# A change to a kernel

A Trainium2 kernel in raw Bass. Each change is traced through the code before it is run; then its result is given, and at the end why.

## The inputs

From the reference program:

~~~python
D_MODEL = 1024
BATCH = 1
SEQ = 256
DEPTH = 2
DEC_BATCH = 1
DEC_SEQ = 64
PAST_LEN = 512
CHUNK = 64
QBLOCK = 128
HEAD_DIM = 64
GROUP_WIDTH = D_MODEL // 4
N_GH = GROUP_WIDTH // HEAD_DIM
RMS_EPS = 1e-6
ROPE_THETA = 10000.0
LRU_WIDTH = GROUP_WIDTH
LRU_BLOCKS = N_GH
LRU_BLOCK = LRU_WIDTH // LRU_BLOCKS
CONV_W = 4
LRU_C = 8.0
MLA_HEADS = N_GH
MLA_Q_RANK = GROUP_WIDTH
MLA_KV_RANK = GROUP_WIDTH // 2
MLA_NOPE = HEAD_DIM
MLA_ROPE = HEAD_DIM // 2
MLA_V = HEAD_DIM
RET_HEADS = N_GH
RET_DK = HEAD_DIM
RET_DV = HEAD_DIM
MLSTM_HEADS = N_GH
MLSTM_DK = HEAD_DIM
MLSTM_DV = HEAD_DIM
FFN_HIDDEN = -(-8 * D_MODEL // (3 * 256)) * 256
IN_SIZES = (LRU_WIDTH, LRU_WIDTH,
            MLA_Q_RANK, MLA_KV_RANK, MLA_ROPE,
            RET_HEADS * RET_DK, RET_HEADS * RET_DK, RET_HEADS * RET_DV, RET_HEADS * RET_DV,
            MLSTM_HEADS * MLSTM_DK, MLSTM_HEADS * MLSTM_DK, MLSTM_HEADS * MLSTM_DV, MLSTM_HEADS * MLSTM_DV,
            2 * MLSTM_HEADS)
~~~

The reference program's inputs, by name, type and shape:

~~~text
x_prompt: float32 [1, 256, 1024]
x_sample: float32 [1, 64, 1024]
cache_mla_ckv: float32 [2, 1, 512, 128]
cache_mla_krope: float32 [2, 1, 512, 32]
state_lru_h: float32 [2, 1, 256]
state_lru_conv: float32 [2, 1, 3, 256]
state_ret: float32 [2, 1, 4, 64, 64]
state_mlstm_C: float32 [2, 1, 4, 64, 64]
state_mlstm_n: float32 [2, 1, 4, 64]
state_mlstm_m: float32 [2, 1, 4]
norm_mix: float32 [2, 1024]
w_in: float32 [2, 1024, 2984]
lru_conv_w: float32 [2, 4, 256]
lru_conv_b: float32 [2, 256]
lru_wa: float32 [2, 4, 64, 64]
lru_ba: float32 [2, 256]
lru_wx: float32 [2, 4, 64, 64]
lru_bx: float32 [2, 256]
lru_lambda: float32 [2, 256]
mla_q_norm: float32 [2, 256]
mla_wq_b: float32 [2, 256, 384]
mla_qn_norm: float32 [2, 64]
mla_qr_norm: float32 [2, 32]
mla_kv_norm: float32 [2, 128]
mla_kr_norm: float32 [2, 32]
mla_wkv_b: float32 [2, 128, 512]
mla_kn_norm: float32 [2, 64]
mlstm_b_if: float32 [2, 8]
out_norm: float32 [2, 1024]
w_out: float32 [2, 1024, 1024]
norm_ffn: float32 [2, 1024]
w_gu: float32 [2, 1024, 5632]
w_down: float32 [2, 2816, 1024]
~~~

## The kernel

This version passes the check below. Parts that the changes do not touch are left out, as marked.

~~~python
from contextlib import ExitStack
import numpy as np
import concourse.bass as bass
from concourse import mybir
ALU = mybir.AluOpType
ACT = mybir.ActivationFunctionType
AX = mybir.AxisListType
F32 = mybir.dt.float32
P = 128
D = 1024
KT = D // P
SEQ, DEC, PAST = 256, 64, 512
DEPTH = 2
T = SEQ + DEC
TP = 384
NT = TP // P
G = 256
H, HD = 4, 64
# ... lines 19 to 25 left out
AW = SEQ + DEC + CONV - 1
# ... lines 27 to 31 left out
PAST_TILES = (3, 5, 6, 4)
# ... lines 33 to 49 left out
def constants():
    parts, at, n = [], {}, 0
    def put(name, a):
        nonlocal n
        full = np.zeros((P, a.shape[1]), np.float32)
        full[:a.shape[0]] = a
        at[name] = (n, a.shape[1])
        parts.append(full)
        n += a.shape[1]
    i = np.arange(P)
    put("ident", np.eye(P))
    put("ones", np.ones((P, P)))
    put("headmean", (i[:, None] // HD == i[None, :] // HD) / HD)
    pos = np.concatenate([np.arange(SEQ), PAST + np.arange(DEC), np.zeros(TP - T)]).astype(np.float32)
# ... lines 64 to 77 left out
    put("cross", np.concatenate([np.exp((np.arange(DEC)[None, :] + 1.0) * lg[row_head(p)][:, None])
# ... lines 79 to 83 left out
    return np.concatenate(parts, 1).astype(np.float32), at
NCONST = constants()[0].shape[1]
ROWS = {}
_n = 0
for _name, _k in (("norm_mix", DEPTH * KT), ("norm_ffn", DEPTH * KT), ("out_norm", DEPTH * KT),
                  ("conv_w", DEPTH * CONV * 2), ("conv_b", DEPTH * 2), ("ba", DEPTH * 2), ("bx", DEPTH * 2),
                  ("lam", DEPTH * 2), ("q_norm", DEPTH * 2), ("h0", DEPTH * 2), ("conv0", DEPTH * 3 * 2),
                  ("qn", DEPTH), ("kn", DEPTH), ("b_i", DEPTH), ("b_f", DEPTH)):
    ROWS[_name] = _n
    _n += _k
NROWS = _n
NGAIN = DEPTH * KT
def layer_uses():
    u = [("cpT", (2,)), ("ms1", (3,))]
    u += [(f"kv{i}", (i + 1,)) for i in range(3, KTILES)]
    dense = [0]
    def d(*names):
# ... lines 101 to 107 stand in the diff
    d("mq0", "mq1", "mk0", "mk1")
    u += [(f"kv{i}", (4 + i,)) for i in range(3)]
    u += [("rT", (3,)), ("gx", (2,)), ("mkt", (6, 7))]
    for h in range(H):
        u += [(f"ds{h}", (2 + h % 2,)), (f"do{h}", (6 + h % 2,))]
    d("rq0", "rq1", "rk0", "rk1")
    fill = [("rv1",), ("rvt0", "lx0", "rvt1"), ("lx1",), ("rg0",)]
# ... lines 115 to 117 left out
    for h in range(H):
# ... lines 119 to 122 left out
        d(*fill[h])
# ... lines 124 to 142 left out
def weight_chunks():
    c = [("ql", "w_in", C_QL, 256), ("kvr", "w_in", C_KV, 168), ("mo", "w_in", C_MO, 256),
# ... lines 145 to 154 left out
LAST_USE = {"kvr": "kvr", "ql": "ql1", "mo": "mo1", "mv": "mv1", "mq": "mq1", "mk": "mk1", "rq": "rq1",
# ... lines 156 to 159 left out
def build(nc, I, O):
    with ExitStack() as ctx:
        def sb(name, shape):
            return ctx.enter_context(nc.sbuf_tensor(name, shape, F32))
        sems = {}
        def sem(name):
            if name not in sems:
                sems[name] = ctx.enter_context(nc.semaphore(name))
            return sems[name]
        ring = sb("ring", [P, SLOTS, SLOT])
        cst = sb("cst", [P, NCONST])
        _, cat = constants()
        def C(name, rows=P):
            a, n = cat[name]
            return cst[0:rows, a:a + n]
        ident = C("ident")
        xT = sb("xT", [P, KT, T])
        hT = sb("hT", [P, KT, TP])
        mixT = sb("mixT", [P, KT, T])
        rstd = sb("rstd", [P, T])
        cols = sb("cols", [P, NROWS])
        bcn = sb("bcn", [P, DEPTH, KVR + 2 * ROPE])
        gq = sb("gq", [P, DEPTH])
        c8 = sb("c8", [P, DEPTH * 2])
        c16 = sb("c16", [P, DEPTH * 2])
        lamt = sb("lamt", [P, 4, DEPTH * 2])
        wqb = sb("wqb", [P, 2, H * QD])
        wkvb = sb("wkvb", [P, H * 2 * HD])
        wa = sb("wa", [P, DEPTH, 2, P])
        wx = sb("wx", [P, DEPTH, 2, P])
        pckv = sb("pckv", [P, 4, KVR])
        pkr = sb("pkr", [P, DEPTH, 4, ROPE])
        ct = sb("ct", [P, DEPTH, H, HD + 1])
        csn = sb("csn", [HD + 1, DEPTH, H, HD])
        s0c = sb("s0c", [P, DEPTH, 2, HD])
        s0n = sb("s0n", [HD, DEPTH, H, HD])
        m0 = sb("m0", [H, DEPTH])
        eps_c = sb("eps_c", [P, 1])
        one_c = sb("one_c", [P, 1])
        AR = 10624
        arena = sb("arena", [P, AR])
# ... lines 201 to 224 left out
        qlT = view(bstart, 2 * TP).rearrange("p (k n) -> p k n", k=2)
        qls = view(bstart + 2 * TP, 2 * TP).rearrange("p (k n) -> p k n", k=2)
# ... lines 227 to 229 left out
        qT = view(bstart + 896, TP)
# ... lines 231 to 248 left out
        work = sb("work", [P, WORK])
        wk = 0
        def part(*shape):
            nonlocal wk
            n = int(np.prod(shape))
            wk += n
            assert wk <= WORK, wk
            names = " ".join("abc"[:len(shape)])
            return work[:, wk - n:wk].rearrange(f"p ({names}) -> p {names}", **dict(zip("abc", shape)))
        qh = part(H, T)
        kf = part(2, TP)
# ... lines 260 to 266 left out
        wt = part(2, 576)
        vw = part(2, NT, HD + 1)
        qg = part(H, P)
# ... lines 270 to 275 left out
        xgm = mixT
# ... lines 277 to 279 left out
        rows = gate[0:NROWS, 0, 0:P]
        cin = ytm[:, :, :, :].rearrange("p t h e -> p (t h e)")[:, 0:DEPTH * 256].rearrange("p (l k a d) -> p l k a d", l=DEPTH, k=2, a=2)
        yst = sb("yst", [P, 6, NT * H])
        sst = sb("sst", [HD + 1, 2, 2, HD])
# ... lines 284 to 290 stand in the diff
        r2 = sb("r2", [H, T])
        r3 = sb("r3", [H, DEC + H])
        nm = sb("nm", [H, TP])
        ctm = sb("ctm", [P, NT, H])
        em = sb("em", [P, NT, H])
        glb = sb("glb", [P, H + 2 * DEC])
        ps = ctx.enter_context(nc.psum_tensor("ps", [P, 8, 512], F32))
        flat = ps[:, :, :].rearrange("p b n -> p (b n)")
        def col(name, i, rows_=P):
            return cols[0:rows_, ROWS[name] + i:ROWS[name] + i + 1]
        uses = layer_uses()
        banks = dict(uses)
# ... lines 303 to 308 left out
        before = {}
# ... lines 310 to 316 left out
        def wait_filled(eng, use, l):
            k = banks[use][0]
            eng.wait_ge(filled[k], l * nfill[k] + order[use])
        def claim(pe, use, l):
            for prev in before[use]:
                if prev is not None:
                    k = banks[prev][0]
                    pe.wait_ge(read[k], l * nfill[k] + order[prev])
                elif l > 0:
                    for k in {banks[last[b_]][0] for b_ in banks[use]}:
                        pe.wait_ge(read[k], l * nfill[k])
                else:
                    top = max(banks[use])
                    pe.wait_ge(sem("x_turned"), top + 1)
                    if 0 in banks[use]:
                        pe.wait_ge(sem("cols_ready"), 1)
        def bank(use, a, n, rows_=P):
            base = banks[use][0] * 512
            return flat[0:rows_, base + a:base + a + n]
        made = {}
        per = {}
        def need(eng, name, l, n, k=None):
            assert per.setdefault(name, n) == n, name
            eng.wait_ge(sem(name), l * n + (n if k is None else k))
        def stepper(eng, chain):
            def step(ins, name=None, bank_read=None):
                if bank_read is not None:
                    use, l = bank_read
                    k = banks[use][0]
                    ins.then_inc(read[k], 1)
                    eng.wait_ge(read[k], l * nfill[k] + order[use])
                    return
                k = name or chain
                made[k] = made.get(k, 0) + 1
                ins.then_inc(sem(k), 1)
                eng.wait_ge(sem(k), made[k])
            return step
        def now_read(eng, use):
            eng.sem_inc(read[banks[use][0]], 1)
# ... lines 356 to 358 left out
        def wait_bank_read(eng, use, l):
            k = banks[use][0]
# ... lines 361 to 363 left out
                wait_filled(eng, LAST_USE[name], l)
            else:
                q, r = int(name[1]), int(name[3])
                eng.wait_ge(sem("y_used"), l * 2 * NQ + 2 * q + r + 1)
# ... lines 368 to 375 stand in the diff
        row("conv_w", DEPTH * CONV * 2, I["lru_conv_w"].rearrange("l j (k p) -> (l j k) p", p=P))
        row("conv_b", DEPTH * 2, I["lru_conv_b"].rearrange("l (k p) -> (l k) p", p=P))
        row("ba", DEPTH * 2, I["lru_ba"].rearrange("l (k p) -> (l k) p", p=P))
        row("bx", DEPTH * 2, I["lru_bx"].rearrange("l (k p) -> (l k) p", p=P))
        row("lam", DEPTH * 2, I["lru_lambda"].rearrange("l (k p) -> (l k) p", p=P))
        row("q_norm", DEPTH * 2, I["mla_q_norm"].rearrange("l (k p) -> (l k) p", p=P))
        row("h0", DEPTH * 2, I["state_lru_h"].rearrange("l b (k p) -> (l b k) p", p=P))
        row("conv0", DEPTH * 6, I["state_lru_conv"].rearrange("l b j (k p) -> (l b j k) p", p=P))
# ... lines 384 to 390 stand in the diff
        SMALL.append((bcn[:, :, KVR + ROPE:], I["mla_qr_norm"].partition_broadcast(P)))
        SMALL.append((m0[:, :], I["state_mlstm_m"].rearrange("l b h -> (b h) l")))
        for l in range(DEPTH):
            SMALL.append((pkr[:, l], I["cache_mla_krope"][l, 0].rearrange("(a p) c -> p a c", p=P)))
            SMALL.append((csn[0:HD, l], I["state_mlstm_C"][l, 0].rearrange("h e d -> e h d")))
            SMALL.append((csn[HD:HD + 1, l], I["state_mlstm_n"][l]))
            SMALL.append((s0n[:, l], I["state_ret"][l, 0].rearrange("h d e -> d h e")))
# ... lines 398 to 402 left out
            for a in range(2):
                rs = slice(a * HD, (a + 1) * HD)
                SMALL.append((s0c[rs, l], s0v[a]))
                CIN.append((cin[rs, l, :, a, :], cv[a]))
                SMALL.append((ct[rs, l, a::2, HD], nv[a]))
                SMALL.append((wa[rs, l, :, rs], wav[a]))
                SMALL.append((wx[rs, l, :, rs], wxv[a]))
        NTABLES = 16 * (len(SMALL[5::2]) + 1)
        @block.sync
        def _(sp):
            for e in range(2):
                half = slice(e * D // 2, (e + 1) * D // 2)
                sp.dma_start(xtm[:, 1, half], I["x_prompt"][0, P:2 * P, half]).then_inc(sem(f"x_loaded{e}"), 16)
                sp.dma_start(xtm[0:DEC, 2, half], I["x_sample"][0, :, half]).then_inc(sem(f"x_loaded{e}"), 16)
            def load_rows(some):
                sp.wait_ge(sem("cleared_small"), 1)
                for dst, src in some:
                    sp.dma_start(dst, src, allow_slow_non_contiguous=True).then_inc(sem("rows_loaded"), 16)
            def load_small(some):
                sp.wait_ge(sem("cleared_small"), 5)
                for dst, src in some:
                    sp.dma_start(dst, src, allow_slow_non_contiguous=True).then_inc(sem("small_loaded"), 16)
            for l in range(DEPTH):
# ... lines 426 to 429 left out
                for i, (name, which, c0, n) in enumerate(CHUNKS):
# ... lines 431 to 433 left out
                    if g == SLOTS:
                        load_small(SMALL[4::2])
# ... lines 436 to 440 left out
                    if which == "w_gu":
# ... lines 442 to 444 left out
                    elif which == "w_down":
# ... lines 446 to 450 left out
                    elif name == "kvr":
# ... lines 452 to 455 left out
                    else:
                        src = w_in if which == "w_in" else w_out
                        dst = slot[:, 0:KT * n].rearrange("p (k n) -> p k n", k=KT)
                        for q in range(2):
                            sp.dma_start(dst[:, 4 * q:4 * q + 4, :],
                                         src[:, 4 * q:4 * q + 4, c0:c0 + n]).then_inc(loaded, 16)
            ndone = 0
            for n, (a, e) in enumerate(((0, 512), (512, 768), (896, 1024), (768, 896))):
# ... lines 464 to 466 left out
                if n < 2:
                    sp.wait_ge(sem("y_out_s"), n + 1)
                    sp.dma_start(O["ys"][0, :, a:e], yout[0:DEC, 2, a:e]).then_inc(sem("y_written"), 16)
# ... lines 470 to 484 left out
        def _(pool):
# ... lines 486 to 506 left out
            def out(dst, src):
                nout[0] += 1
                pool.dma_start(dst, src, allow_slow_non_contiguous=True).then_inc(sem("out_done"), 16)
# ... lines 510 to 517 left out
            for l in range(DEPTH):
                if l == 0:
# ... lines 520 to 523 left out
                    wait_chunk(pool, "ql", 0)
# ... lines 525 to 557 left out
                def rotate(n):
# ... lines 559 to 571 left out
                    else:
                        step(nc.gpsimd.tensor_tensor(kf[:, p, 0:T], raws[n], t2, ALU.add), "rk_ready")
# ... lines 574 to 608 left out
                if l + 1 < DEPTH:
                    wait_filled(pool, f"yc{NQ - 1}", l)
                    for t, val in ((qh[HD:P, 0::2, :], 0.0), (qh[0:HD, 1::2, :], 0.0), (kf[:, :, T:TP], 0.0),
                                   (wt[:, :, T:576], 0.0), (qg[:, :, DEC:P], 0.0), (vaug[:, :, :, HD:HD + 1], 1.0)):
# ... lines 613 to 615 left out
        def _(pe):
            mm = nc.tensor.matmul
            def fill(ins, use):
                ins.then_inc(filled[banks[use][0]], 1)
            pe.wait_ge(sem("set_up"), 1)
            for _ in range(WARM):
                mm(ps[:, 7, 0:P], dmx[:, 0:P], dmx[:, 0:P], start=True, stop=True)
            pe.wait_ge(sem("x_cleared"), 1)
            def turn_x(ks):
                pe.wait_ge(sem(f"x_loaded{ks[0] // (KT // 2)}"), 64 if ks[0] == 0 else 48)
                for k in ks:
                    for t in range(NT):
                        ins = nc.tensor.transpose(ps[:, k, t * P:(t + 1) * P], xtm[:, t, k * P:(k + 1) * P], ident)
# ... lines 629 to 632 left out
            claim(pe, "ms1", 0)
            for n, k in enumerate((0, 2, 4, 5, 6, 7)):
                if n == 4:
                    pe.wait_ge(sem("gain_rows"), 16)
                    nc.tensor.transpose(ps[:, 0, 0:NGAIN], rows[0:NGAIN, :], ident[0:NGAIN, 0:NGAIN]).then_inc(
                        sem("rows_turned"), 1)
# ... lines 639 to 643 left out
            fill(ins, "ms1")
            def norm_sum(use, l):
                claim(pe, use, l)
# ... lines 647 to 652 left out
                fill(ins, use)
            def feature(use, l, name, c, m, right=hT, ks=range(KT)):
                if ks[0] == 0:
                    claim(pe, use, l)
                    wait_chunk(pe, name, l)
# ... lines 658 to 664 stand in the diff
            def value_tiles(which, l, p):
                u = f"{which}t{p}"
                claim(pe, u, l)
                need(pe, "v_raw", l, 4, (0 if which == "mv" else 2) + p + 1)
                if which == "rv":
                    need(pe, "wt_pad", l, 1)
                for t in range(NT):
                    ins = nc.tensor.transpose(bank(u, t * P, P), wt[:, p, t * P:(t + 1) * P], ident)
                fill(ins, u)
            def key_tiles(use, l, ready, n):
                claim(pe, use, l)
                need(pe, ready, l, n)
                for t in range(NT):
                    for p in range(2):
                        ins = nc.tensor.transpose(bank(use, t * G + p * P, P), kf[:, p, t * P:(t + 1) * P], ident)
                fill(ins, use)
            def causal_scores(use, l, h):
                claim(pe, use, l)
                q, k = qh[:, h, :], kf[:, h // 2, :]
                mm(bank(use, 0, 256), k[:, 0:128], q[:, 0:256], start=True, stop=True)
                mm(bank(use, 256, 128), k[:, 128:256], q[:, 128:256], start=True, stop=True)
                fill(mm(bank(use, 448, 64), k[:, 256:384], q[:, 256:320], start=True, stop=True), use)
            def head_out(use, l, h, wready, e, state, cross, mlstm):
                claim(pe, use, l)
                need(pe, wready, l, H, h + 1)
                w = wt[:, h % 2, :]
# ... lines 691 to 696 left out
                for s, tiles in enumerate(((0, 1), (2,))):
                    for t in tiles:
# ... lines 699 to 701 left out
                        ins = mm(bank(use, 200 + 64 * s, 64, e), a, b_, start=(t == tiles[0]), stop=(t == tiles[-1]))
                fill(ins, use)
            def turn_out(use, l, src, ready):
                claim(pe, use, l)
                need(pe, ready, l, 1)
                for p in range(2):
                    for t in range(NT):
                        ins = nc.tensor.transpose(
                            bank(use, p * 512 + t * P, P),
                            src[:, t, 2 * p:2 * p + 2, :].rearrange("q a e -> q (a e)"), ident)
                fill(ins, use)
            def past_latents(l):
                claim(pe, "cpT", l)
                pe.wait_ge(sem("latents_loaded"), 48 + 80 * l)
                for a in range(4):
                    ins = nc.tensor.transpose(bank("cpT", a * P, P), pckv[:, a, :], ident)
                fill(ins, "cpT")
            for l in range(DEPTH):
                def latents_out(tiles):
                    for i in tiles:
                        claim(pe, f"kv{i}", l)
                        lat = pastT[:, (i - 3) * P:(i - 2) * P] if i >= 3 else ckvT[:, i * P:(i + 1) * P]
                        fill(mm(bank(f"kv{i}", 0, 512), lat, wkvb[:, :], start=True, stop=True), f"kv{i}")
# ... lines 725 to 733 stand in the diff
                    feature("ql0", l, "ql", 0, P, xgm)
                feature("ql1", l, "ql", P, P, xgm, range(0, 6))
                if l == 0:
                    past_latents(0)
                feature("ql1", l, "ql", P, P, xgm, range(6, KT))
                if l == 0:
                    pe.wait_ge(sem("rows_loaded"), 16 * len(ROWLOADS))
                    pe.wait_ge(sem("x_turned"), KT)
                    nc.tensor.transpose(ps[:, 7, 0:NROWS], rows[:, :], ident[0:NROWS, 0:NROWS]).then_inc(
# ... lines 743 to 749 stand in the diff
                wait_chunk(pe, "kvr", l)
                w = chunk("kvr", l, 168)
                for t in range(NT):
                    for k in range(KT):
                        ins = mm(bank("kvr", t * 168, 168), hT[:, k, t * P:(t + 1) * P], w[:, k, :],
                                 start=(k == 0), stop=(k == KT - 1))
                fill(ins, "kvr")
                for p in range(2):
                    feature(f"mo{p}", l, "mo", p * P, P)
                if l == 0:
                    pe.wait_ge(sem("cin_loaded"), 16 * len(CIN))
                    wait_bank_read(pe, "ms1", l)
                    for ll in range(DEPTH):
                        for p in range(2):
# ... lines 764 to 775 stand in the diff
                need(pe, "ckv_new", l, 1)
                for t in range(NT):
                    ins = nc.tensor.transpose(bank("cnT", t * P, P), ckvn[:, t, :], ident)
                fill(ins, "cnT")
                claim(pe, "qms", l)
# ... lines 781 to 783 left out
                fill(ins, "qms")
                for p in range(2):
                    value_tiles("mv", l, p)
                for t in range(NT):
                    claim(pe, f"qt{t}", l)
# ... lines 789 to 791 left out
                    fill(ins, f"qt{t}")
                if l == 0:
                    pe.wait_ge(sem("small_loaded"), 16 * len(SMALL[4::2]))
                    pe.wait_ge(sem("tables_loaded"), NTABLES)
                    pe.wait_ge(sem("consts_loaded"), 16 * 5)
                for p in range(2):
                    feature(f"mq{p}", l, "mq", p * P, P)
                for p in range(2):
                    feature(f"mk{p}", l, "mk", p * P, P)
                need(pe, "ckvT", l, 1)
                latents_out(range(3))
                claim(pe, "rT", l)
# ... lines 804 to 806 left out
                for n, src in enumerate((r1, nm)):
                    for t in range(NT):
                        ins = nc.tensor.transpose(bank("rT", (n * NT + t) * H, H), src[:, t * P:(t + 1) * P],
                                                  ident[0:H, 0:H])
                fill(ins, "rT")
                claim(pe, "gx", l)
                mm(bank("gx", 0, H), C("ones", H), r3[:, DEC:DEC + H], start=True, stop=True)
                for p in range(2):
                    ins = mm(bank("gx", H + p * DEC, DEC), C("pairrow", H)[:, p * P:(p + 1) * P], r3[:, 0:DEC],
                             start=True, stop=True)
                fill(ins, "gx")
                feature("rq0", l, "rq", 0, P)
# ... lines 819 to 822 left out
                def turn_keys(h, what="kq"):
                    if "k" in what:
                        u = f"bk{h}"
                        claim(pe, u, l)
                        need(pe, "kb_ready", l, 1)
                        for i in range(KTILES):
                            ins = nc.tensor.transpose(bank(u, i * P, P, QD), kb[:, i, h, :], ident)
                        fill(ins, u)
                    if "q" in what:
                        u = f"bq{h}"
                        claim(pe, u, l)
                        need(pe, "q_ready", l, 1)
                        for t in range(NT):
                            ins = nc.tensor.transpose(bank(u, t * P, P, QD), qtm[:, t, h, :], ident)
                        fill(ins, u)
                def value_part(p, ks):
                    u = f"rv{p}"
                    if ks[0] == 0:
                        claim(pe, u, l)
# ... lines 842 to 846 left out
                    if ks[-1] == KT - 1:
                        fill(ins, u)
                d_scores(0)
                for h in range(H):
                    if h + 1 < H:
                        u, name, p = (("rq1", "rq", 1), ("rk0", "rk", 0), ("rk1", "rk", 1))[h]
                        feature(u, l, name, p * P, P)
# ... lines 854 to 861 left out
                    head_out(f"do{h}", l, h, "w_d", HD + 1, ct[:, l, h, :], qg[:, h, :], True)
# ... lines 863 to 970 left out
                def product(use, l, i, p, right, opens, closes):
                    w, n = quarters(MIX_CHUNKS[i], l)
                    at = {1: 0, 2: 2, 6: 1, 5: 0, 7: 1, 3: 0, 4: 1}[p]
# ... lines 974 to 1046 left out
                for q in range(NQ):
# ... lines 1048 to 1052 left out
                    for u in (ya, yb, yc):
                        claim(pe, u, l)
                    for r in range(3):
# ... lines 1056 to 1070 left out
                        if closes:
                            fill(ins, ya)
                        product(yb, l, i, 5, a_sum(0), opens, closes)
                        ins = product(yb, l, i, 7, a_sum(None), opens, closes)
                        if closes:
                            fill(ins, yb)
                        product(yc, l, i, 3, raw_a(1, 1), opens, closes)
                        ins = product(yc, l, i, 4, a_sum(2), opens, closes)
                        if closes:
                            fill(ins, yc)
# ... lines 1081 to 1092 left out
            def tail_product(r):
                w, n = quarters(f"y{NQ - 1}_{r}", DEPTH - 1)
                for k in range(n):
                    ins = mm(ps[:, 7, 0:HT], w[:, k, 1, 0, :], aT[:, 2 * (4 * r + k) + 1, 0:HT],
# ... lines 1097 to 1110 left out
        def _(act):
# ... lines 1112 to 1118 left out
            for dst, src in ROWLOADS[1::2]:
                act.dma_start(dst, src, allow_slow_non_contiguous=True).then_inc(sem("rows_loaded"), 16)
            act.preload_act_table_set("natural_log_exp_and_others")
            act.wait_ge(sem("set_up"), 3)
            def rsqrt_(l, dst, src, n, rows_=P, name=None, use=None, tmp=None):
                tmp = dst if tmp is None else tmp
                step(A(tmp, src, ACT.Ln, scale=1.0 / n, bias=eps_c[0:rows_, :]), bank_read=(use, l) if use else None)
                step(A(dst, tmp, ACT.Exp, scale=-0.5), name)
            def sigmoid(x, ones, name):
                step(A(x, x, ACT.Exp, scale=-1.0))
                step(A(x, x, ACT.Ln, bias=ones))
                step(A(x, x, ACT.Exp, scale=-1.0), name)
            def squares(l, which, tiles=range(KT)):
                for k in tiles:
                    if which == 0 and l == 0:
                        act.wait_ge(sem("x_turned"), k + 1)
                    elif which == 0:
                        need(act, "x_new", l - 1, 2 * KT, KT + k + 1)
# ... lines 1137 to 1147 stand in the diff
            def past_copy(l):
                wait_filled(act, "cpT", l)
                step(A(pastT, bank("cpT", 0, 512), ACT.Copy), "past_T")
                now_read(act, "cpT")
            for l in range(DEPTH):
                if l == 0:
# ... lines 1154 to 1160 stand in the diff
                        wait_filled(act, u, l)
                        kv = bank(u, 0, 512).rearrange("p (h e) -> p h e", h=H)
                        step(A(vb[:, i, :, :], kv[:, :, HD:], ACT.Copy), "vb_ready")
                        if n0 + n > 0:
                            need(act, "k_ms", l, KTILES, n0 + n)
                        step(A(ksq[:, :, :], kv[:, :, 0:HD], ACT.Square), "k_squared")
                def latent_squares(p):
                    need(act, "qlat_raw", l, 2, p + 1)
                    step(A(qls[:, p, 0:T], qls[:, p, 0:T], ACT.Square), "qlat_sq")
                need(act, "arena_b", l, 1)
                if l > 0:
                    key_stats(PAST_TILES[0:2], 0)
                latent_squares(0)
                if l > 0:
                    key_stats(PAST_TILES[2:], 2)
                if l == 0:
                    past_copy(0)
                latent_squares(1)
                if l == 0:
                    key_stats(PAST_TILES, 0)
                need(act, "kvr_gif_args", l, 2, 1)
                step(A(small[:, 0:NT], small[:, 8:8 + NT], ACT.Ln, scale=1.0 / KVR, bias=eps_c[:, :]))
# ... lines 1183 to 1189 stand in the diff
                if l == 0:
                    act.wait_ge(sem("lam"), 1)
                    A(lamt[:, 1, :], lamt[:, 0, :], ACT.Exp, scale=-1.0).then_inc(sem("lam_exp"), 1)
                def value_raw(u, p):
                    wait_filled(act, u, l)
                    step(A(wt[:, p, 0:T], bank(u, 0, T), ACT.Copy), "v_raw")
                    now_read(act, u)
                def value_copy(which, grp, p):
                    u = f"{which}t{p}"
                    wait_filled(act, u, l)
                    step(A(vaug[:, :, 2 * p:2 * p + 2, 0:HD],
                           bank(u, 0, NT * P).rearrange("p (t h e) -> p t h e", t=NT, h=2), ACT.Copy), f"vaug_{grp}")
# ... lines 1202 to 1205 left out
                step(A(ckvT[:, 0:3 * P], bank("cnT", 0, 3 * P), ACT.Copy), "ckvT")
# ... lines 1207 to 1215 left out
                step(A(small[:, 20:32], small[:, 44:56], ACT.Ln, scale=1.0 / HD, bias=eps_c[:, :]))
                step(A(small[:, 32:44], small[:, 56:68], ACT.Ln, scale=1.0 / ROPE, bias=eps_c[:, :]))
                step(A(small[:, 20:44], small[:, 20:44], ACT.Exp, scale=-0.5), "q_stats")
                for p in range(2):
                    wait_filled(act, f"mk{p}", l)
                    step(A(kf[:, p, 0:T], bank(f"mk{p}", 0, T), ACT.Copy, scale=0.125), "mk_ready")
# ... lines 1222 to 1228 left out
                step(A(ctm[:, :, :].rearrange("p t h -> p (t h)"), bank("rT", 0, 12), ACT.Copy))
                step(A(em[:, :, :].rearrange("p t h -> p (t h)"), bank("rT", 12, 12), ACT.Exp), bank_read=("rT", l))
                wait_filled(act, "gx", l)
                step(A(glb[:, :], bank("gx", 0, H + 2 * DEC), ACT.Exp), "glb")
                now_read(act, "gx")
                wait_filled(act, "mkt", l)
                step(A(ktm[:, :, :].rearrange("p t n -> p (t n)"), bank("mkt", 0, NT * G), ACT.Copy), "ktm_d")
                now_read(act, "mkt")
                def raw_copy(n):
                    u = ("rq0", "rq1", "rk0", "rk1")[n]
                    wait_filled(act, u, l)
                    step(A(raws[n], bank(u, 0, T), ACT.Copy, scale=1.0 if n < 2 else 0.125), "raw_c")
# ... lines 1241 to 1250 left out
                def keys_copy(h):
# ... lines 1252 to 1254 left out
                    step(A(kT[0:QD, :], bank(f"bk{h}", 0, KTILES * P, QD), ACT.Copy), "kT")
# ... lines 1256 to 1266 left out
                def probs_copy(h):
# ... lines 1268 to 1271 left out
                    step(A(pT[:, 0:384], bank(u, 0, 384), ACT.Copy))
                    step(A(pT[0:64, 384:512], bank(u, 384, 128, 64), ACT.Copy))
                    step(A(pT[:, 512:1024], bank(u, 512, 512), ACT.Copy), "pT")
                    now_read(act, u)
                def conv_input(k):
                    step(A(xpad[:, k, 259:262], cols[:, ROWS["conv0"] + l * 6 + k:ROWS["conv0"] + l * 6 + k + 5:2], ACT.Copy))
# ... lines 1278 to 1281 left out
                def gelu_input(k):
                    wait_filled(act, f"lg{k}", l)
                    step(A(lg[:, k, 0:SEQ], bank(f"lg{k}", 0, SEQ), ACT.Copy))
                    step(A(lg[:, k, AS:AW], bank(f"lg{k}", SEQ, DEC), ACT.Copy), "lg")
# ... lines 1286 to 1310 left out
                step(A(ktm[:, :, :].rearrange("p t n -> p (t n)"), bank("rkt", 0, NT * G), ACT.Copy), "ktm_c")
# ... lines 1312 to 1323 left out
                for t in range(2):
                    step(A(aa[:, t, :], ri[:, 0, t, :], ACT.Exp, scale=c8[:, 2 * l + t:2 * l + t + 1]))
# ... lines 1326 to 1329 left out
                step(A(fl(aw), fl(aw), ACT.Exp, scale=0.5), "au")
# ... lines 1331 to 1343 left out
                def gate_silu(j):
# ... lines 1345 to 1347 left out
                    step(A(ps[:, 6 + j % 2, 0:T], cb[:, j % 2, 0:T], ACT.Silu), "silu")
                for j in range(1, FT):
                    wait_filled(act, f"fa{j}", l)
                    step(A(p1c[:, j % 2, :], bank(f"fa{j}", 0, HT), ACT.Copy), "p1_copied")
# ... lines 1352 to 1354 left out
                for q in range(NQ):
                    if l == DEPTH - 1 and q == NQ - 1:
                        for t in range(2):
                            act.wait_ge(sem("y_turned"), t + 1)
                            step(A(yout[:, t, 0:512], ps[:, 6 + t, :], ACT.Copy), "y_out")
                        act.wait_ge(sem("y_turned"), 3)
                        step(A(yout[0:DEC, 2, 0:512], ps[0:DEC, 0, :], ACT.Copy), "y_out_s")
                        act.wait_ge(sem("y_turned"), 5)
                        step(A(yout[:, 0:2, 512:768], ps[:, 1, :].rearrange("p (t n) -> p t n", t=2), ACT.Copy), "y_out")
                        act.wait_ge(sem("y_turned"), 6)
                        step(A(yout[0:DEC, 2, 512:768], ps[0:DEC, 2, 0:256], ACT.Copy), "y_out_s")
                    if l + 1 < DEPTH and q == NQ - 1:
                        past_copy(l + 1)
                    wait_filled(act, f"ya{q}", l)
# ... lines 1369 to 1374 stand in the diff
            step(A(yout[:, 0:2, 896:1024], ps[:, 1, 0:256].rearrange("p (t n) -> p t n", t=2), ACT.Copy), "y_out")
            act.dma_start(O["ys"][0, :, 768:1024], yout[0:DEC, 2, 768:1024]).then_inc(sem("y_written"), 16)
        @block.vector
        def _(dve):
            step = stepper(dve, "dve_chain")
            v = nc.vector
            step(v.memset(dmx[:, 0:P], 0.0), "set_up")
            step(v.memset(eps_c[:, :], EPS), "set_up")
# ... lines 1383 to 1389 stand in the diff
            step(v.memset(ybm[DEC:P, 2, :, :], 0.0))
            for k in range(KT):
                dve.wait_ge(sem("pre_filled"), k + 1)
                step(v.tensor_copy(xT[:, k, :], ps[:, k, 0:T]), "x_turned")
            def normalise(l, gain):
                need(dve, "rstd", l, 2, 1)
                for k in range(KT):
                    step(v.scalar_tensor_tensor(out=hT[:, k, 0:T], in0=xT[:, k, :], scalar=col(gain, l * KT + k),
# ... lines 1398 to 1419 left out
            def group_out(l, use, k0, gated_):
                wait_filled(dve, use, l)
                for p in range(2):
                    gain = col("out_norm", l * KT + k0 + p)
# ... lines 1424 to 1433 left out
            def lam_tables():
                lam = cols[:, ROWS["lam"]:ROWS["lam"] + DEPTH * 2]
                step(v.scalar_tensor_tensor(out=lamt[:, 0, :], in0=lam, scalar=-1.0, in1=lam, op0=ALU.mult, op1=ALU.max), "lam")
                step(v.memset(gq[:, :], SCALE))
                step(v.scalar_tensor_tensor(out=gq[0:HD, :], in0=cols[0:HD, ROWS["qn"]:ROWS["qn"] + DEPTH], scalar=SCALE,
                                            in1=cols[0:HD, ROWS["kn"]:ROWS["kn"] + DEPTH], op0=ALU.mult, op1=ALU.mult))
# ... lines 1440 to 1454 left out
            def state_tables():
                dve.wait_ge(sem("rows_turned"), 3)
                step(v.tensor_copy(ct[:, :, :, 0:HD], ps[:, 3, :].rearrange("p (l h d) -> p l h d", l=DEPTH, h=H)), "ct_ready")
            for l in range(DEPTH):
                if l == 0:
# ... lines 1460 to 1469 stand in the diff
                    for n, i in enumerate(tiles):
                        need(dve, "k_squared", l, KTILES, n0 + n + 1)
                        step(v.tensor_copy(kb[:, i, :, 0:HD],
                                           bank(f"kv{i}", 0, 512).rearrange("p (h e) -> p h e", h=H)[:, :, 0:HD]),
                             bank_read=(f"kv{i}", l))
                        step(v.tensor_reduce(small[:, 72 + 4 * i:76 + 4 * i], ksq[:, :, :], AX.X, ALU.add), "k_ms")
                def query_latents(p):
                    wait_filled(dve, f"ql{p}", l)
                    step(v.tensor_tensor(qls[:, p, 0:T], bank(f"ql{p}", 0, T), rstd[:, :], ALU.mult), "qlat_raw")
                    step(v.scalar_tensor_tensor(out=qlT[:, p, 0:T], in0=bank(f"ql{p}", 0, T), scalar=col("q_norm", 2 * l + p),
                                                in1=rstd[:, :], op0=ALU.mult, op1=ALU.mult))
                    now_read(dve, f"ql{p}")
                def latent_sum():
                    step(v.memset(qlT[:, :, T:TP], 0.0), "qlat")
# ... lines 1484 to 1495 stand in the diff
                if l == 0:
                    key_copies(PAST_TILES, 0)
# ... lines 1498 to 1504 stand in the diff
                step(v.tensor_tensor(sc[:, :, 0:KVR], ckvn[:, :, :], ckvn[:, :, :], ALU.mult))
                step(v.tensor_tensor(sc[:, :, KVR:KVR + ROPE], krn[:, :, :], krn[:, :, :], ALU.mult))
                step(v.tensor_reduce(small[:, 8:11], sc[:, :, 0:KVR], AX.X, ALU.add))
# ... lines 1508 to 1513 left out
                step(v.tensor_tensor(ckvn[:, :, :], ckvn[:, :, :],
                                     bcn[:, l, 0:KVR].unsqueeze(1).broadcast_to([P, NT, KVR]), ALU.mult), "ckv_new")
                for p in range(2):
# ... lines 1517 to 1526 stand in the diff
                                     small[:, 3:6].unsqueeze(2).broadcast_to([P, NT, ROPE]), ALU.mult))
                step(v.tensor_tensor(krn[:, :, :], krn[:, :, :],
                                     bcn[:, l, KVR:KVR + ROPE].unsqueeze(1).broadcast_to([P, NT, ROPE]), ALU.mult))
# ... lines 1530 to 1540 left out
                step(v.scalar_tensor_tensor(out=lfr[:, :], in0=gff[:, :], scalar=0.0, in1=lfr[:, :],
                                            op0=ALU.min, op1=ALU.subtract))
                need(dve, "qlat_rstd", l, 1)
                for t in range(NT):
                    wait_filled(dve, f"qt{t}", l)
                    step(v.tensor_scalar(qtm[:, t, :, :].rearrange("p h e -> p (h e)"), bank(f"qt{t}", 0, H * QD),
                                         small[:, 16 + t:17 + t], None, ALU.mult), bank_read=(f"qt{t}", l))
                now_made(dve, "q_copied")
                one = C("ones", H)[:, 0:1]
                for a, e, init in ((0, SEQ, 0.0), (SEQ, T, m0[:, l:l + 1])):
                    step(v.tensor_tensor_scan(bro[:, a:e], C("ones", H)[:, 0:1].broadcast_to([H, e - a]), lfr[:, a:e],
                                              0.0, ALU.mult, ALU.add))
                    step(v.tensor_tensor_scan(mro[:, a:e], lfr[:, a:e], gif[:, a:e], init, ALU.add, ALU.max))
                step(v.tensor_tensor(r1[:, 0:T], gif[:, :], bro[:, :], ALU.subtract))
                step(v.tensor_tensor(r2[:, :], bro[:, :], mro[:, :], ALU.subtract))
                step(v.tensor_scalar(r3[:, 0:DEC], r2[:, SEQ:T], m0[:, l:l + 1], None, ALU.add))
                step(v.tensor_scalar(r3[:, DEC:DEC + H], ident[0:H, 0:H], r3[:, DEC - 1:DEC], None, ALU.mult))
                step(v.tensor_scalar(nm[:, 0:T], mro[:, :], -1.0, None, ALU.mult), "m_rows")
# ... lines 1559 to 1563 left out
                for p in range(2):
                    wait_filled(dve, f"mq{p}", l)
                    for a in range(2):
                        rs = slice(a * HD, (a + 1) * HD)
                        ins = v.tensor_copy(qh[rs, 2 * p + a, :], ps[rs, banks[f"mq{p}"][0], 0:T])
# ... lines 1569 to 1584 left out
                key_copies(range(3), KTILES - 3)
                if l == 0:
                    dve.wait_ge(sem("small_loaded"), 16 * len(SMALL[4::2]))
                    dve.wait_ge(sem("tables_loaded"), NTABLES)
                need(dve, "glb", l, 1)
                for p in range(2):
                    step(v.tensor_tensor(qg[:, 2 * p:2 * p + 2, 0:DEC], qh[:, 2 * p:2 * p + 2, SEQ:T],
                                         glb[:, H + p * DEC:H + (p + 1) * DEC].unsqueeze(1).broadcast_to([P, 2, DEC]),
                                         ALU.mult), "qg_d" if p else None)
                wait_bank_read(dve, "rT", l)
                def tails(h, src, e):
                    end = src[:, 255::128].unsqueeze(2).broadcast_to([P, NT, e])
# ... lines 1597 to 1629 left out
                def key_rows():
                    for i in range(KTILES):
                        src = krr[:, i, :] if i < 3 else pkr[:, l, i - 3, :]
# ... lines 1633 to 1670 left out
                def b_out(h):
# ... lines 1672 to 1677 left out
                    step(v.tensor_scalar(ybm[0:DEC, 2, h, :], bank(f"bo{h}", 128, 64, DEC), rs3[0:DEC, 2:3], None, ALU.mult),
                         bank_read=(f"bo{h}", l))
# ... lines 1680 to 1913 left out
    arrays, ins, outs = {}, {}, {}
# ... lines 1915 to 1917 left out
        ins[name] = nc.dram_tensor(f"in_{name}", a.shape, _mybir.dt.from_np(a.dtype), kind="ExternalInput").ap()
# ... lines 1919 to 1921 left out
    for name, shape in _OUTS:
# ... lines 1923 to 1926 left out
~~~

## The check

Each version is built for the chip and then run in the instruction-level simulator with its race detector on. The run must end, and the outputs must be finite and agree with the reference within bounds. A version can fail by a data race, a semaphore race, a deadlock, NaN or inf, wrong values, a read of memory that it has not written, or a refusal by the build. The simulator fills memory that was never written with NaN and refuses most reads of bytes that still belong to an earlier tile.

## Change 1, to the kernel above

~~~diff
--- before.py
+++ after.py
@@ -101,7 +101,7 @@
         for n in names:
             u.append((n, (dense[0] % 2,)))
             dense[0] += 1
-    d("ql0", "ql1", "kvr", "mo0", "mo1", "mig", "mfg", "mv0", "mv1")
+    d("ql0", "ql1", "kvr", "mo0", "mo1", "mgt", "mv0", "mv1")
     u += [("cnT", (4,)), ("qms", (5,))]
     d("mvt0", "mvt1")
     u += [("qt0", (6,)), ("qt1", (7,)), ("qt2", (2,))]
@@ -284,7 +284,7 @@
         gif = raw[0:H, 0, :]
         gff = raw[0:H, 1, :]
         lfr = raw[0:H, 2, :]
-        mift = sb("mift", [P, NT, 2 * H])
+        mift = sb("mift", [P, NT, 64])
         bro = raw[0:H, 3, :]
         mro = sb("mro", [H, T])
         r1 = sb("r1", [H, TP])
@@ -368,8 +368,8 @@
         block = ctx.enter_context(nc.Block())
         SMALL = []
         r = ROWS
-        def row(name, n, src):
-            SMALL.append((rows[r[name]:r[name] + n, 0:src.shape[-1]], src))
+        def row(name, n, src, at=0):
+            SMALL.append((rows[r[name]:r[name] + n, at:at + src.shape[-1]], src))
         row("norm_mix", DEPTH * KT, I["norm_mix"].rearrange("l (k p) -> (l k) p", p=P))
         row("norm_ffn", DEPTH * KT, I["norm_ffn"].rearrange("l (k p) -> (l k) p", p=P))
         row("out_norm", DEPTH * KT, I["out_norm"].rearrange("l (k p) -> (l k) p", p=P))
@@ -384,7 +384,7 @@
         row("qn", DEPTH, I["mla_qn_norm"])
         row("kn", DEPTH, I["mla_kn_norm"])
         row("b_i", DEPTH, I["mlstm_b_if"][:, 0:H])
-        row("b_f", DEPTH, I["mlstm_b_if"][:, H:2 * H])
+        row("b_f", DEPTH, I["mlstm_b_if"][:, H:2 * H], at=32)
         GAINS, ROWLOADS, SMALL, CIN = SMALL[0], SMALL[1:], [], []
         SMALL.append((bcn[:, :, 0:KVR], I["mla_kv_norm"].partition_broadcast(P)))
         SMALL.append((bcn[:, :, KVR:KVR + ROPE], I["mla_kr_norm"].partition_broadcast(P)))
@@ -658,7 +658,10 @@
                 w = chunk(name, l, 256)
                 for k in ks:
                     if right is not hT:
-                        pe.wait_ge(sem("mix_gained"), l * KT + k + 1)
+                        if l == 0 and k < KT // 2:
+                            pe.wait_ge(sem("cols_ready"), k + 2)
+                        else:
+                            pe.wait_ge(sem("mix_gained"), l * KT // 2 + k + 1 - (0 if l else KT // 2))
                     ins = mm(bank(use, 0, T, m), w[:, k, c:c + m], right[:, k, 0:T], start=(k == 0), stop=(k == KT - 1))
                 if ks[-1] == KT - 1:
                     fill(ins, use)
@@ -725,9 +728,9 @@
                 if l > 0:
                     need(pe, "past_T", l, 1)
                     latents_out(PAST_TILES[0:2])
-                    feature("ql0", l, "ql", 0, P, xgm, range(0, 4))
+                    feature("ql0", l, "ql", 0, P, xgm, range(0, 2))
                     norm_sum("ms1", l)
-                    feature("ql0", l, "ql", 0, P, xgm, range(4, KT))
+                    feature("ql0", l, "ql", 0, P, xgm, range(2, KT))
                     latents_out(PAST_TILES[2:])
                     pe.wait_ge(sem("recleared"), 6 * l)
                 else:
@@ -743,7 +746,7 @@
                         sem("rows_turned"), 1)
                     need(pe, "past_T", l, 1)
                     latents_out(PAST_TILES[0:2])
-                    pe.wait_ge(sem("cols_ready"), 2)
+                    pe.wait_ge(sem("cols_ready"), KT // 2 + 2)
                     latents_out(PAST_TILES[2:])
                 need(pe, "normed", l, KT)
                 claim(pe, "kvr", l)
@@ -764,12 +767,11 @@
                             ins = nc.tensor.transpose(ps[:, 3, (2 * ll + p) * P:(2 * ll + p + 1) * P],
                                                       cin[:, ll, p].rearrange("q a d -> q (a d)"), ident)
                     ins.then_inc(sem("rows_turned"), 1)
-                for u, a in (("mig", 0), ("mfg", H)):
-                    claim(pe, u, l)
-                    need(pe, "mif_copied", l, 1)
-                    for t in range(NT):
-                        ins = nc.tensor.transpose(bank(u, t * P, P, H), mift[:, t, a:a + H], ident)
-                    fill(ins, u)
+                claim(pe, "mgt", l)
+                need(pe, "mif_copied", l, 1)
+                for t in range(NT):
+                    ins = nc.tensor.transpose(bank("mgt", t * P, P, 32 + H), mift[:, t, 0:32 + H], ident)
+                fill(ins, "mgt")
                 for p in range(2):
                     feature(f"mv{p}", l, "mv", p * P, P)
                 claim(pe, "cnT", l)
@@ -1137,11 +1139,11 @@
                     else:
                         need(act, "x_new", l, 2 * KT, k + 1)
                     step(A(hT[:, k, 0:T], xT[:, k, :], ACT.Square), "squared")
-                    if which == 0 and l > 0:
-                        A(xgm[:, k, :], xT[:, k, :], ACT.Copy, scale=col("norm_mix", l * KT + k)).then_inc(sem("mix_gained"), 1)
-                        act.wait_ge(sem("mix_gained"), l * KT + k + 1)
                     if which == 1:
                         step(A(xg[:, k, :], xT[:, k, :], ACT.Copy, scale=col("norm_ffn", l * KT + k)), "x_gained")
+            def mix_gains(l, tiles):
+                for k in tiles:
+                    A(xgm[:, k, :], xT[:, k, :], ACT.Copy, scale=col("norm_mix", l * KT + k)).then_inc(sem("mix_gained"), 1)
             def norm_stat(use, l):
                 wait_filled(act, use, l)
                 rsqrt_(l, rstd[:, :], bank(use, 0, T), D, name="rstd", use=use)
@@ -1154,7 +1156,10 @@
                     squares(l, 0)
                 if l > 0:
                     squares(l, 0, range(KT - 2, KT))
+                    mix_gains(l, range(KT - 2, KT))
                 norm_stat("ms1", l)
+                if l == 0:
+                    mix_gains(l, range(KT // 2, KT))
                 def key_stats(tiles, n0):
                     for n, i in enumerate(tiles):
                         u = f"kv{i}"
@@ -1183,7 +1188,7 @@
                 step(A(small[:, 3:3 + NT], small[:, 11:11 + NT], ACT.Ln, scale=1.0 / ROPE, bias=eps_c[:, :]))
                 step(A(small[:, 0:6], small[:, 0:6], ACT.Exp, scale=-0.5), "kvr_gif_done")
                 if l == 0:
-                    act.wait_ge(sem("cols_ready"), 2)
+                    act.wait_ge(sem("cols_ready"), KT // 2 + 2)
                 need(act, "kvr_gif_args", l, 2, 2)
                 step(A(lfr[:, :], lfr[:, :], ACT.Exp, scale=-1.0))
                 step(A(lfr[:, :], lfr[:, :], ACT.Ln, bias=one_c[0:H, :]), "kvr_gif_done")
@@ -1369,6 +1374,7 @@
                     step(A(p1c[:, q % 2, :], bank(f"ya{q}", 0, HT), ACT.Copy), "p1_copied")
                     if q > 0 and l + 1 < DEPTH:
                         squares(l + 1, 0, range(2 * q - 2, 2 * q))
+                        mix_gains(l + 1, range(2 * q - 2, 2 * q))
             act.wait_ge(sem("y_turned"), 7)
             step(A(yout[0:DEC, 2, 768:1024], ps[0:DEC, 0, 0:256], ACT.Copy), "y_out_s")
             act.wait_ge(sem("y_turned"), 9)
@@ -1383,7 +1389,7 @@
             step(v.memset(one_c[:, :], 1.0), "set_up")
             step(v.memset(xtm[DEC:P, 2, :], 0.0), "x_cleared")
             step(v.memset(hT[:, :, T:TP], 0.0), "x_cleared")
-            for t in (kf[:, :, T:TP], wt[:, :, T:576], qg[:, :, DEC:P], r1[:, T:TP], nm[:, T:TP],
+            for t in (mift[:, :, :], kf[:, :, T:TP], wt[:, :, T:576], qg[:, :, DEC:P], r1[:, T:TP], nm[:, T:TP],
                       qh[:, :, :]):
                 step(v.memset(t, 0.0))
             step(v.memset(vaug[:, :, :, HD:HD + 1], 1.0))
@@ -1460,10 +1466,8 @@
                     dve.wait_ge(sem("pre_filled"), KT)
                     dve.wait_ge(sem("rows_turned"), 1)
                     step(v.tensor_copy(cols[:, 0:NGAIN], ps[:, 0, 0:NGAIN]), "cols_ready")
-                    for k in range(KT):
-                        v.tensor_scalar(xgm[:, k, :], xT[:, k, :], col("norm_mix", k), None, ALU.mult).then_inc(
-                            sem("mix_gained"), 1)
-                        dve.wait_ge(sem("mix_gained"), k + 1)
+                    for k in range(KT // 2):
+                        step(v.tensor_scalar(xgm[:, k, :], xT[:, k, :], col("norm_mix", k), None, ALU.mult), "cols_ready")
                 now_made(dve, "arena_b")
                 normalise(l, "norm_mix")
                 def key_copies(tiles, n0):
@@ -1484,12 +1488,12 @@
                     step(v.memset(qls[:, 0, T:TP], 0.0))
                     need(dve, "qlat_sq", l, 2)
                     step(v.tensor_tensor(qls[:, 0, 0:T], qls[:, 0, 0:T], qls[:, 1, 0:T], ALU.add), "qlat")
-                if l > 0:
-                    key_copies(PAST_TILES[0:2], 0)
-                else:
+                if l == 0:
                     dve.wait_ge(sem("rows_turned"), 2)
                     step(v.tensor_copy(cols[:, NGAIN:], ps[:, 7, NGAIN:NROWS]), "cols_ready")
                 query_latents(0)
+                if l > 0:
+                    key_copies(PAST_TILES[0:2], 0)
                 if l > 0:
                     key_copies(PAST_TILES[2:], 2)
                 query_latents(1)
@@ -1498,7 +1502,8 @@
                 latent_sum()
                 wait_filled(dve, "kvr", l)
                 kvr = bank("kvr", 0, 504).rearrange("p (t n) -> p t n", t=NT)
-                step(v.tensor_copy(mift[:, :, :], kvr[:, :, 160:168]), "mif_copied")
+                step(v.tensor_copy(mift[:, :, :].rearrange("p t (g n) -> p t g n", g=2)[:, :, :, 0:H],
+                                   kvr[:, :, 160:168].rearrange("p t (g n) -> p t g n", g=2)), "mif_copied")
                 step(v.tensor_copy(ckvn[:, :, :], kvr[:, :, 0:KVR]))
                 step(v.tensor_copy(krn[:, :, :], kvr[:, :, KVR:160]), bank_read=("kvr", l))
                 sc = ysq[:, :, :, :].rearrange("p t h e -> p t (h e)")
@@ -1517,10 +1522,11 @@
                     wait_filled(dve, f"mo{p}", l)
                     step(v.tensor_scalar(gate[:, p, :], bank(f"mo{p}", 0, T), SIG_MIN, None, ALU.max), "gate_arg")
                     now_read(dve, f"mo{p}")
-                wait_filled(dve, "mig", l)
-                step(v.tensor_scalar(gif[:, :], bank("mig", 0, T, H), col("b_i", l, H), None, ALU.add), bank_read=("mig", l))
-                wait_filled(dve, "mfg", l)
-                step(v.tensor_scalar(gff[:, :], bank("mfg", 0, T, H), col("b_f", l, H), None, ALU.add), bank_read=("mfg", l))
+                wait_filled(dve, "mgt", l)
+                step(v.tensor_scalar(gif[:, :], bank("mgt", 0, T, H), col("b_i", l, H), None, ALU.add))
+                f_at = banks["mgt"][0]
+                step(v.tensor_scalar(gff[:, :], ps[32:32 + H, f_at, 0:T], cols[32:32 + H, ROWS["b_f"] + l:ROWS["b_f"] + l + 1],
+                                     None, ALU.add), bank_read=("mgt", l))
                 step(v.scalar_tensor_tensor(out=lfr[:, :], in0=gff[:, :], scalar=-1.0, in1=gff[:, :],
                                             op0=ALU.mult, op1=ALU.max), "kvr_gif_args")
                 step(v.tensor_tensor(krn[:, :, :], krn[:, :, :],
~~~

### Trace

1. Hunks in order.
 - `layer_uses`: `mig`,`mfg` become `mgt`, which shifts later bank parity.
 - `mift` grows to [P,3,64].
 - `row` takes `at`; `b_f` moves to columns 32:36 of `rows`.
 - `feature`: xgm waits split between `cols_ready` and `mix_gained`.
 - `ql0` in layer 1 splits at k=2.
 - PE waits `cols_ready` 6.
 - One 36-column transpose set fills `mgt`.
 - ACT: `mix_gains` leaves `squares`, and gains calls in layer 0, layer 1 and the q loop.
 - ACT waits `cols_ready` 6.
 - DVE: `mift` memset; xgm k=0..3 only, on `cols_ready`; `query_latents(0)` before `key_copies`; 4-D `mift` copy; gate adds from `mgt`.

2. Banks. The new dense order is ql0 0, ql1 1, kvr 0, mo0 1, mo1 0, mgt 1, mv0 0, mv1 1, mvt0 0, mvt1 1, mq0 0. The printed users go through `banks` or `bank`, and `claim` derives its waits from `before`. `mgt` uses 384 columns of one bank. Its one read increment is on the second add via `bank_read=("mgt", l)`, and its one fill is `fill(ins, "mgt")`. The first add is a chain step that completes before the second. The counts agree.

3. `mift`. Who writes columns 4:32, which the transpose `mift[:, t, 0:32 + H]` reads? The memset of `mift[:, :, :]` at the start does, as a waited step. The copy then fills 0:4 and 32:36: `g=2` over 64 gives groups of 32, cut to 0:H, against 8 split into 2 by 4. The shapes match at [P,3,2,4]. The transpose waits on `mif_copied`. The growth is 56*3*4 = 672 bytes per partition. The total cannot be formed because allocations are left out.

4. `b_f`. `rows[r:r+2, 32:36]` is turned to `cols[32:36, b_f+l]`. The add reads PSUM partitions 32:36 and the scalar at 32, and writes `gff` at 0:4. There is one PSUM tensor input and starts are on quadrants. The output quadrant differs from the input's; the Trainium skill treats that as a held instruction, not as illegal. A two-SBUF-tensor hazard does not arise, since the SBUF input is only a pointer scalar.

5. `mix_gained` counts. ACT makes 4 in layer 0 (k=4..7). For layer 1 it makes k=0..5 at q=1,2,3 and k=6,7 before `norm_stat`, so the total is 12. PE waits in layer 0: k=4 gives 0+5-4 = 1, k=7 gives 4. In layer 1: k=0 gives 5, k=2 gives 7, k=7 gives 12. All match, and there is one incrementing engine. The increments ride on the activations, so dropping ACT's own wait leaves PE's waits sound.

6. `cols_ready` counts. DVE makes 1 for the gains, 2..5 for k=0..3, and 6 for the tail. PE k=0 waits 2 and k=3 waits 5. The later waits of 6 cover the tail copy. Any `cols_ready` wait in left-out lines cannot be judged.

7. Layer 1 reorder: can DVE and ACT block each other? DVE first waits for ql0. PE reaches it after `latents_out(PAST_TILES[0:2])` into banks 4 and 6, `norm_sum`, and gained tiles up to 12. ACT gives k=6,7 before `norm_stat`, which needs only ms1. ACT then runs `key_stats`, whose second tile needs `k_ms`. DVE supplies that after `query_latents(0)`, which itself needs only ql0 and `rstd`. The kv6 and kv4 tiles come after the ql0 fill. No cycle forms.

8. Layer 0 liveness. PE's ql0 at k=4 needs ACT's gains, ACT needs the ms1 fill, and PE issued that before ql0. It proceeds.

9. Layer 0 operands of `mix_gains(l, range(KT // 2, KT))`. The activation reads `xT[:, k, :]` and `col("norm_mix", k)`, that is `cols` columns 4..7 of `norm_mix`. xT is covered by `act.wait_ge(sem("x_turned"), k + 1)` in `squares`, up to 8. Who writes `cols`? DVE: `step(v.tensor_copy(cols[:, 0:NGAIN], ps[:, 0, 0:NGAIN]), "cols_ready")`, after `pre_filled` 8 and `rows_turned` 1, and later than its last `x_turned` increment. So `x_turned` 8 does not cover it.

10. Does `norm_stat` bring the order? Its lines are `wait_filled(act, use, l)` and `rsqrt_`, whose waits are for ACT's own increments. The ms1 fill comes from PE. Before it PE claims ms1: its top bank is 3, so it waits `x_turned` 4, and the `cols_ready` branch needs bank 0 in the use. At n=4 PE waits `gain_rows` and transposes to bank 0, incrementing `rows_turned`. That is a signal from PE to DVE, with no printed reply before the fill. PE's first printed `cols_ready` wait is in `claim(pe, "ql0", 0)`, issued after the ms1 fill. PE lines 629-632 and 639-643 are left out; nothing printed shows they wait for the gains copy.

11. What did the old code do? DVE did all eight layer-0 xgm tiles behind its own `cols_ready` step, so ACT read no gain there. ACT's earliest printed `cols_ready` wait is `act.wait_ge(sem("cols_ready"), KT // 2 + 2)` before the gate exponentials, well after these gains. `need(act, "arena_b", l, 1)`, which would also imply the copy, comes after `mix_gains` too. The new read therefore has no printed ordering with the write. In time, DVE normally finishes its small copy while PE runs the last sum matmuls and ACT runs Ln and Exp, so values would likely be right, but nothing enforces it.

12. Other xgm accesses. DVE writes tiles 0..3 and ACT tiles 4..7, which are disjoint. In the q loop ACT writes mixT at the same q as before, following `squares`, so its earlier mixT readers are no less finished. ACT's later operations do not read xgm.

13. Weighing. Banks, counts, deadlock and operand rules close on printed lines. The open place is ACT's layer-0 read of `cols` gains 4..7 against DVE's copy, with no semaphore path. The race detector is expected to report that pair early in layer 0, before any value could matter. The residual chance of passing rests on the omitted PE lines ordering the ms1 fill after the copy. The forecast is a data race.

Verdict before the run: it fails with a data race (chance of passing: 23 in 100).

### Result

The version failed with a data race.

~~~text
RaceCondition: Single-core race (core 0)
READ(cols) without proper synchronization with prior op WRITE(cols) which is DVE instruction #23, but this READ is only synchronized with DVE instructions through #22.
Prior Instruction I-7045 : DVE TensorCopy wait:S[rows_turned]>=1 out=[dt.float32@cols_set:[[108, 128], [1, 16]]] in=[dt.float32@ps_set:[[4096, 128], [1, 16]]]  update:S[cols_ready]++1
Current Instruction I-5748 : ACT Activation wait:S[rstd]>=1 out=[dt.float32@mixT_set+1280:[[2560, 128], [1, 320]]] in=[dt.float32@xT_set+1280:[[2560, 128], [1, 320]], 0, dt.float32@cols_set+4:[[108, 128], [1, 1]], 0] func=ActivationFunctionType.Copy  update:S[mix_gained]++1
~~~

## Trying a fix

Steps 9 to 11 found this. The message's DVE instruction #23 is the gains copy incrementing `cols_ready`; the ACT read at `cols_set+4` is gain k=4. ACT needs that copy's first increment. Waiting directly before the layer-0 `mix_gains` protects all four reads without delaying `norm_stat`.

~~~diff
--- before.py
+++ after.py
@@ -1160,4 +1160,5 @@
                 norm_stat("ms1", l)
                 if l == 0:
+                    act.wait_ge(sem("cols_ready"), 1)
                     mix_gains(l, range(KT // 2, KT))
                 def key_stats(tiles, n0):
~~~

The gains copy makes the first `cols_ready` increment, and the other five follow it in DVE steps that wait, so the count of 1 is sound. The copy needs only `pre_filled` and the first `rows_turned`, neither of which needs these ACT gains, so no cycle forms. Layer 1 reads come after ACT's wait for 6. The remaining risk is a hidden fault, chiefly the unwaited `mix_gained` increments or the larger `mift`. Chance of passing: 84 in 100.

The patched version passed the check.

The run confirms that the added wait clears the reported race and that no other check fails; the patched version was not run on a chip. The patch cures the fault: the wait names the increment that the gains copy makes. It keeps the whole change and gives up only ACT's freedom to start the layer-0 gains before that copy. The `mgt` and `mift` hunks passed only together with the rest.

## Why change 1 failed

The rule is that a wait on the increment of an engine's compute instruction covers that engine's compute instructions up to the one that made it, and none after. The Trainium skill's architecture page says that engines run in parallel and synchronize only through semaphores, so a chip has the hazard too: a late DVE copy would give ACT stale scales. Before the change DVE formed all eight layer-0 tiles itself, behind its own waited step.

The trace in hindsight. Steps 9 to 11 decided it, and they hold. Step 10 rested on left-out PE lines; the first run settles that they supply no ordering. Step 3's 672 bytes stands on a recount: the old last dimension is 2*4 = 8 and the new one 64, so 56 is right. Step 5's 4 and 12, step 6's 6 and step 2's banks also recount correctly. Step 4 gives a wrong reason for the held instruction: the skill's VectorE page compares an input's start quadrant with that of the last input from the same memory, and an output's with that of the last output to it, never the output with the input. The second add is held because its PSUM input and its scalar start in quadrant 1, after the first add's started in quadrant 0; that it is legal stands. The patched version's pass closes the doubts on deadlock, `mgt` and the `b_f` operand, for the simulator only.

To carry over. When work moves to another engine, list every operand it reads, small scale columns included, and find for each a wait on that engine that is met only after the write; a wait on the writer's earlier increments does not cover its next instruction.
